# A change to a kernel

A Trainium2 kernel in Tile. Each change is traced through the code before it is run; then its result is given, and at the end why.

## The inputs

From the reference program:

~~~python
D_MODEL = 1024
BATCH = 1
SEQ = 256
DEPTH = 2
HEAD_DIM = 64
N_HEADS_MOBA = 6
N_HEADS_DIL = 6
N_HEADS_MEM = 4
D_MOBA = N_HEADS_MOBA * HEAD_DIM
D_DIL = N_HEADS_DIL * HEAD_DIM
D_MEM = N_HEADS_MEM * HEAD_DIM
D_MIX = D_MOBA + D_DIL + D_MEM
D_IN = 4 * D_MOBA + 4 * D_DIL + 2 * D_MEM
N_MEM = 256
MOBA_BLOCK = 256
MOBA_TOPK = 3
MOBA_Q_CHUNK = 32
DIL_PATTERNS = ((128, 1), (512, 4), (2048, 16))
ROPE_THETA = 10000.0
EPS = 1e-6
kernel_name = "hybrid_moba_dilated_memxattn"
_drawn_inputs = setup_inputs
def setup_inputs(seed: int = 0) -> dict:
    key = jax.random.key(seed)
    ks = jax.random.split(key, 10)
    f32 = jnp.float32
    x = jax.random.normal(ks[0], (BATCH, SEQ, D_MODEL), f32)
    mem = jax.random.normal(ks[1], (BATCH, N_MEM, D_MODEL), f32)
    norm_g = 1.0 + 0.02 * jax.random.normal(ks[2], (DEPTH, D_MODEL), f32)
    w_in = jax.random.normal(ks[3], (DEPTH, D_MODEL, D_IN), f32) * D_MODEL ** -0.5
    w_out = jax.random.normal(ks[4], (DEPTH, D_MIX, D_MODEL), f32) * (D_MIX ** -0.5) / math.sqrt(2 * DEPTH)
    mem_norm_g = 1.0 + 0.02 * jax.random.normal(ks[5], (DEPTH, D_MODEL), f32)
    w_mem_kv = jax.random.normal(ks[6], (DEPTH, D_MODEL, 2 * D_MEM), f32) * D_MODEL ** -0.5
    qk_g = 1.0 + 0.02 * jax.random.normal(ks[7], (DEPTH, 6, HEAD_DIM), f32)
    return {"x": x, "mem": mem, "norm_g": norm_g, "w_in": w_in, "w_out": w_out,
            "mem_norm_g": mem_norm_g, "w_mem_kv": w_mem_kv, "qk_g": qk_g}
def setup_inputs(seed=0):
    import zlib
    import numpy as np
    out = dict(_drawn_inputs(seed))
    spreads = {}
    factors = {'mem': 2.819, 'norm_g': 8.0, 'mem_norm_g': 8.0, 'qk_g': 8.0}
    for name, (base, spread) in spreads.items():
        noise = np.random.default_rng([zlib.crc32(name.encode()), seed]).standard_normal(out[name].shape)
        drawn = base * np.exp(spread * noise) if base else spread * noise
        out[name] = __import__('jax').numpy.asarray(drawn.astype(out[name].dtype))
    for name, factor in factors.items():
        out[name] = (out[name] * factor).astype(out[name].dtype)
    return out
~~~

## The kernel

This version passes the check below.

~~~python
from contextlib import ExitStack
import numpy as np
import concourse.bass as bass
import concourse.tile as tile
from concourse import mybir
from concourse._compat import with_exitstack
from concourse.masks import make_identity
F32 = mybir.dt.float32
F32R = mybir.dt.float32r
AF = mybir.ActivationFunctionType
ALU = mybir.AluOpType
AX = mybir.AxisListType
P = 128
T = 256
NT = T // P
D = 1024
KD = D // P
HD = 64
DEPTH = 2
EPS = 1e-6
RAW_BUFS = 3
SPLIT_BUFS = 5
SLOTS = 4
PR_BUFS = 3
PT_BUFS = 4
O_BUFS = 1
D_NORM, D_MEM, D_QK, D_SOFTMAX, D_PT, D_EVAC = 8, 1, 2.5, 5, 2.5, 4
D_FIRST_MEM, D_NEXT_MEM, D_PAIR, D_HEAD = 1, 3, 2, 1
WARM = 17
NEG = -1e30
THETA = 10000.0
C_CAUSAL, C_DIL, C_COS, C_SIN, C_END = 0, 256, 640, 768, 896
def shape_constants():
    q = np.arange(T)[:, None]
    k = np.arange(T)[None, :]
    causal = np.where(k <= q, 0.0, NEG)
    count = (k <= q) * ((q - k <= 128) * 1 + ((q - k) % 4 == 0) + ((q - k) % 16 == 0))
    dil = np.where(count > 0, np.log(np.maximum(count, 1)), NEG)
    half = HD // 2
    inv = (THETA ** (-np.arange(half) / half)).astype(np.float32)
    ang = (np.arange(T, dtype=np.float32)[:, None] * inv[None, :]).astype(np.float64)
    cos, sin = np.cos(ang), np.sin(ang)
    cos2 = np.concatenate([cos, cos], axis=1)
    sin2 = np.concatenate([-sin, sin], axis=1)
    out = np.zeros((P, C_END), np.float32)
    out[:, C_CAUSAL:C_CAUSAL + 256] = causal[P:]
    out[:, C_DIL:C_DIL + 128] = dil[:P, :P]
    out[:, C_DIL + 128:C_DIL + 384] = dil[P:]
    for t in range(NT):
        out[:, C_COS + t * HD:C_COS + (t + 1) * HD] = cos2[t * P:(t + 1) * P]
        out[:, C_SIN + t * HD:C_SIN + (t + 1) * HD] = sin2[t * P:(t + 1) * P]
    return out
@with_exitstack
def hybrid_kernel(ctx: ExitStack, tc: tile.TileContext, x, mem, mem_t, gains, w_in, w_out, w_mem_kv, qk_g, const, out):
    nc = tc.nc
    cp = ctx.enter_context(tc.tile_pool(name="cp", bufs=1))
    wp = ctx.enter_context(tc.tile_pool(name="wp", bufs=2))
    sp = ctx.enter_context(tc.tile_pool(name="sp", bufs=2))
    acc_p = ctx.enter_context(tc.tile_pool(name="acc", bufs=4, space=bass.MemoryType.PSUM))
    wk_p = ctx.enter_context(tc.tile_pool(name="wk", bufs=3, space=bass.MemoryType.PSUM))
    o_p = ctx.enter_context(tc.tile_pool(name="op", bufs=O_BUFS, space=bass.MemoryType.PSUM))
    def work():
        return wk_p.tile([P, 512], F32, tag="wk", name="wk")
    ident = cp.tile([P, P], F32, name="ident")
    make_identity(nc, ident)
    mhalf = cp.tile([P, 16], F32, name="mhalf")
    nc.vector.memset(mhalf, -0.5)
    nc.scalar.activation(cp.tile([P, 16], F32, name="table"), mhalf, AF.Square)
    pinning = [True]
    def pin(ins):
        return tc.keep_in_program_order(ins) if pinning[0] else ins
    memT = cp.tile([P, KD, T], F32, name="memT")
    mem_sb = cp.tile([P, NT, D], F32, name="mem_sb")
    x_sb = cp.tile([P, NT, D], F32, name="x_sb")
    gT = cp.tile([P, 32], F32, name="gT")
    def load_mem(k0, k1):
        pin(nc.sync.dma_start(memT[:, k0:k1], mem_t[k0 * P:k1 * P, :].rearrange("(k p) t -> p k t", p=P)))
    clock, tasks = [0.0], []
    def pe(ins, us):
        tc.keep_in_program_order(ins)
        clock[0] += us
    def mm(out, a, b, start=True, stop=True, shared=False):
        n = b.shape[-1]
        us = 0.02 if shared else max(0.107, n / 2400) if b.dtype == F32R else max(0.214, n / 600)
        pe(nc.tensor.matmul(out, a, b, start=start, stop=stop), us)
    def transpose(out, a):
        pe(nc.tensor.transpose(out, a, ident), 0.109)
    warm = o_p.tile([P, T], F32, tag="o", name="warm")
    def keep_warm(n):
        for _ in range(n):
            pe(nc.tensor.transpose(warm[:, 0:P], ident, ident), 0)
    keep_warm(WARM)
    def poll():
        for task in list(tasks):
            if task[0] <= clock[0]:
                try:
                    task[0] = next(task[1]) + clock[0]
                except StopIteration:
                    tasks.remove(task)
    def spawn(gen, delay):
        tasks.append([clock[0] + delay, gen])
    def finish(enough):
        while not enough():
            clock[0] = max(clock[0], min(t[0] for t in tasks))
            poll()
    def until(cond):
        while not cond():
            yield 0.3
    def products(groups, first, last, x_moves=False):
        for i, j in ((0, 0), (1, 0), (0, 1)):
            for acc, k, x, w in groups:
                a, b = (w[j], x[i]) if x_moves else (x[i], w[j])
                mm(acc, a, b, start=k == first and i + j == 0, stop=k == last and j == 1)
    def rsqrt(dst, ss, n, scale):
        ms = sp.tile([P, n], F32, tag="ms", name="ms", bufs=4)
        pin(nc.vector.tensor_scalar(ms, ss, scale, EPS, op0=ALU.mult, op1=ALU.add))
        pin(nc.gpsimd.tensor_tensor(dst, ms, mhalf[:, :n], op=ALU.pow))
    def row_scale(src, t, name, junk):
        ss = sp.tile([P, 1], F32, tag="ss", name="ss", bufs=4)
        pin(nc.scalar.activation(junk, src[:, t], AF.Square, accum_out=ss))
        r = sp.tile([P, 1], F32, tag=name, name=name, bufs=2)
        rsqrt(r, ss, 1, 1.0 / D)
        return r
    def xm_tiles():
        return [sp.tile([P, KD, T], F32R, tag=c, name=c, bufs=2) for c in ("xmh", "xml")]
    def transposed(src, k2, spare=False):
        ps = (o_p.tile([P, 2 * T], F32, tag="o", name="o") if spare else work()).rearrange(
            "p (a t q) -> p a t q", a=2, t=NT)
        for a in range(2):
            for t in range(NT):
                transpose(ps[:, a, t], src[:, t, (k2 + a) * P:(k2 + a + 1) * P])
        return ps.rearrange("p a t q -> p a (t q)")
    def split_x(dst, v, g, k2):
        hi, lo = dst
        for a in range(2):
            k = k2 + a
            pin(nc.scalar.activation(hi[:, k], v[:, a], AF.Copy, scale=g[:, k:k + 1]))
        for a in range(2):
            k = k2 + a
            pin(nc.vector.scalar_tensor_tensor(lo[:, k], v[:, a], g[:, k:k + 1], hi[:, k].bitcast(F32),
                                               op0=ALU.mult, op1=ALU.subtract))
    cst = cp.tile([P, C_END], F32, name="cst")
    gB = cp.tile([P, DEPTH, 6, HD], F32, name="gB")
    def load_gains(a, b):
        pin(nc.sync.dma_start(gB[:, :, a:b], bass.AP(tensor=qk_g.tensor, offset=qk_g.offset + a * HD,
                                                     ap=[[0, P], [6 * HD, DEPTH], [HD, b - a], [1, HD]])))
    def prepare_tables(l):
        tab = sp.tile([P, 4, 2, NT, HD], F32, tag="tab", name="tab", bufs=1)
        keep = tc.keep_in_program_order
        for kind in range(4):
            g = gB[:, l, kind]
            if kind % 2 == 0:
                keep(nc.gpsimd.tensor_scalar(g, g, 0.125, None, op0=ALU.mult))
            gs = g.rearrange("p (s d) -> p s d", s=2)[:, ::-1, :]
            for t in range(NT):
                keep(nc.gpsimd.tensor_tensor(tab[:, kind, 0, t], g, cst[:, C_COS + t * HD:C_COS + (t + 1) * HD],
                                             op=ALU.mult))
                keep(nc.gpsimd.tensor_tensor(
                    tab[:, kind, 1, t].rearrange("p (s d) -> p s d", s=2), gs,
                    cst[:, C_SIN + t * HD:C_SIN + (t + 1) * HD].rearrange("p (s d) -> p s d", s=2), op=ALU.mult))
        return tab
    whole = []
    def project(xs, chunk, n):
        accs = [acc_p.tile([P, 512], F32, tag="acc", name="acc")[:, :n] for _ in range(NT)]
        def steps():
            for k0, nk, w in chunk:
                if len(w) == 1:
                    for k in range(nk):
                        for t in range(NT):
                            mm(accs[t], whole[0][:, k0 + k, t * P:(t + 1) * P], w[0][:, k], start=k0 + k == 0, stop=False)
                        yield
                    continue
                for ks in [range(nk)] if pinning[0] and nk < 4 else [[k] for k in range(nk)]:
                    products([(accs[t], k0 + k, [x[:, k0 + k, t * P:(t + 1) * P] for x in xs], [p[:, k] for p in w])
                              for t in range(NT) for k in ks], 0, KD - 1)
                    yield
        return accs, steps()
    def project_t(xs, chunk, n):
        accs = [acc_p.tile([P, 512], F32, tag="acc", name="acc")[:, :T] for _ in range(n // P)]
        def steps():
            for k0, nk, w in chunk:
                for k in range(nk):
                    products([(acc, k0 + k, [x[:, k0 + k] for x in xs], [p[:, k, e * P:(e + 1) * P] for p in w])
                              for e, acc in enumerate(accs)], 0, KD - 1, x_moves=True)
                    yield
        return accs, steps()
    def run(projection):
        accs, steps = projection
        for _ in steps:
            poll()
        return accs
    def heads(v):
        return v.rearrange("p (h d) -> p h d", d=HD)
    def normed(acc, n, dst, tables):
        h = n // HD
        sq = sp.tile([P, n], F32, tag="sq", name="sq", bufs=2)
        pin(nc.scalar.activation(sq, acc, AF.Square))
        ss = sp.tile([P, h], F32, tag="hss", name="hss", bufs=4)
        pin(nc.vector.tensor_reduce(ss, heads(sq), axis=AX.X, op=ALU.add))
        rs = sp.tile([P, h], F32, tag="hrs", name="hrs", bufs=4)
        rsqrt(rs, ss, h, 1.0 / HD)
        t1 = sp.tile([P, n], F32, tag="t1", name="t1", bufs=2)
        pin(nc.vector.tensor_tensor(heads(t1), heads(acc), tables[0][:, None, :].to_broadcast([P, h, HD]),
                                    op=ALU.mult))
        if len(tables) > 1:
            t2 = sq
            half = dict(s=2, d=HD // 2)
            pin(nc.vector.tensor_tensor(t2.rearrange("p (h s d) -> p h s d", **half),
                                        acc.rearrange("p (h s d) -> p h s d", **half)[:, :, ::-1, :],
                                        tables[1].rearrange("p (s d) -> p s d", s=2)[:, None]
                                        .to_broadcast([P, h, 2, HD // 2]), op=ALU.mult))
            pin(nc.vector.tensor_tensor(t1, t1, t2, op=ALU.add))
        pin(nc.vector.tensor_tensor(heads(dst), heads(t1), rs.unsqueeze(2).to_broadcast([P, h, HD]), op=ALU.mult))
    live = dict(pr=0, pT=0, o=0, heads=0, pairs=0, s=0, t=0, v=0)
    def pair_of_heads(qn, kn, pair, masks, v, gate, ready, finished):
        ps = work()
        for t in range(NT):
            transpose(ps[:, t * P:(t + 1) * P], qn[:, t, pair * P:(pair + 1) * P])
            transpose(ps[:, 256 + t * P:256 + (t + 1) * P], kn[:, t, pair * P:(pair + 1) * P])
        qkT = sp.tile([P, 2, T], F32, tag="qkT", name="qkT", bufs=SLOTS)
        nc.scalar.copy(qkT.rearrange("p c t -> p (c t)"), ps)
        me = live["pairs"]
        live["pairs"] += 1
        yield D_QK
        yield from until(lambda: live["s"] == me and live["pr"] + 2 <= PR_BUFS)
        live["s"] += 1
        live["pr"] += 2
        scores = [work() for _ in range(2)]
        spans = [slice(0, 2 * P), slice(2 * P, 4 * P)] if masks is None else [slice(0, P), slice(P, 3 * P)]
        for t in range(NT):
            for j in range(2):
                q, k = (qkT[j * HD:(j + 1) * HD, c] for c in range(2))
                mm(scores[j][:, spans[t]], q[:, t * P:(t + 1) * P], k[:, 0:spans[t].stop - spans[t].start])
        pTs = []
        for j in range(2):
            rest = head(2 * me + j, scores[j], spans, masks, pTs)
            spawn(rest, next(rest))
        yield D_SOFTMAX
        yield from until(lambda: len(pTs) == 2)
        yield D_PT
        yield from until(lambda: live["v"] == me and live["o"] < O_BUFS and max(ready.values()) <= clock[0])
        live["v"] += 1
        live["o"] += 1
        o = o_p.tile([P, T], F32, tag="o", name="o")
        late = slice(0, T) if masks is None else slice(P, T)
        n = 2 * T if masks is None else T + P
        for t, to in ((0, slice(0, T)), (1, late)):
            for j in range(2):
                h = 2 * pair + j
                mm(o[j * HD:(j + 1) * HD, to], v[:, t, h * HD:(h + 1) * HD], pTs[j][:, t * T:n if t else T],
                   start=t == 0, stop=t == 1, shared=j)
        live["pT"] -= 2
        yield 0.6
        y = sp.tile([P, T], F32, tag="y", name="y", bufs=2)
        nc.vector.scalar_tensor_tensor(y, o, 0.5, gate[:, pair], op0=ALU.mult, op1=ALU.mult)
        live["o"] -= 1
        finished(y)
    def head(me, s, spans, masks, pTs):
        pr = sp.tile([P, 512], F32, tag="pr", name="pr", bufs=PR_BUFS)
        nm = sp.tile([P, NT], F32, tag="nm", name="nm", bufs=4)
        sums = sp.tile([P, NT], F32, tag="sums", name="sums", bufs=4)
        if masks is None:
            nc.vector.tensor_reduce(nm, s.rearrange("p (t k) -> p t k", t=NT), axis=AX.X, op=ALU.max, negate=True)
            for t in range(NT):
                nc.scalar.activation(pr[:, spans[t]], s[:, spans[t]], AF.Exp, bias=nm[:, t:t + 1],
                                     accum_out=sums[:, t:t + 1])
            blocks = [0, 2 * P, P, 3 * P]
        else:
            for t in range(NT):
                nc.vector.tensor_tensor_reduce(out=pr[:, spans[t]], in0=s[:, spans[t]], in1=masks[t], scale=-1.0,
                                               scalar=3e38, op0=ALU.add, op1=ALU.min, accum_out=nm[:, t:t + 1])
                nc.scalar.activation(pr[:, spans[t]], pr[:, spans[t]], AF.Exp, scale=-1.0, bias=nm[:, t:t + 1],
                                     accum_out=sums[:, t:t + 1])
            blocks = [0, P, 2 * P]
        rinv = sp.tile([P, NT], F32, tag="rinv", name="rinv", bufs=4)
        nc.vector.reciprocal(rinv, sums)
        for t in range(NT):
            nc.scalar.activation(pr[:, spans[t]], pr[:, spans[t]], AF.Copy, scale=rinv[:, t:t + 1])
        yield D_SOFTMAX + D_HEAD * (me % 2)
        yield from until(lambda: live["t"] == me and live["pT"] < PT_BUFS)
        live["t"] += 1
        live["pT"] += 1
        n = P * len(blocks)
        ps = work()
        for i, c in enumerate(blocks):
            transpose(ps[:, i * P:(i + 1) * P], pr[:, c:c + P])
        live["pr"] -= 1
        pT = sp.tile([P, 512], F32, tag="pT", name="pT", bufs=PT_BUFS)
        nc.scalar.copy(pT[:, :n], ps[:, :n])
        pTs.append(pT)
    in_cols = {}
    for i, name in enumerate(["aq", "ak", "av", "ag", "bq", "bk", "bv", "bg"]):
        in_cols[name] = (i * 384, 384)
    for side in "ab":
        c = in_cols[side + "g"][0]
        in_cols[side + "g0"], in_cols[side + "g1"] = (c, 256), (c + 256, 128)
    in_cols["mq"] = (3072, 256)
    in_cols["mg"] = (3328, 256)
    e_rows = {"om": (6, 2), "ob": (3, 3), "oa": (0, 3)}
    order = []
    for l in range(DEPTH):
        order += [(l, c) for c in ["mkv", "mq", "mg", "bq", "bk", "bv", "bg0", "bg1", "aq", "ak", "av", "ag0", "ag1", "om", "ob", "oa"]]
    units = []
    for i, (l, c) in enumerate(order):
        if c in e_rows:
            e0, n = e_rows[c]
            units += [(i, a, min(2, n - a), D) for a in range(0, n, 2)]
        else:
            n = 512 if c == "mkv" else in_cols[c][1]
            nk = 8 if n <= 256 else 4
            units += [(i, a, nk, n) for a in range(0, KD, nk)]
    splits = []
    for u, (i, a, nk, n) in enumerate(units):
        step = 1024 // n
        splits += [(u, b, step, n) for b in range(a, a + nk, step)]
    raws, parts, loaded = {}, {}, [0]
    def loads():
        while loaded[0] < len(units):
            u = loaded[0]
            loaded[0] += 1
            i, a, nk, n = units[u]
            l, c = order[i]
            if c == "mkv":
                src = w_mem_kv[l]
            elif c in in_cols:
                src = w_in[l][:, in_cols[c][0]:in_cols[c][0] + n]
            else:
                src = w_out[l][e_rows[c][0] * P:, :]
            raws[u] = wp.tile([P, nk, n], F32, tag="raw", name="raw", bufs=RAW_BUFS)
            step = 1 if u == 0 else 2 if u == 1 else nk
            for b in range(0, nk, step):
                e = b + step
                pin(nc.sync.dma_start(raws[u][:, b:e],
                                      src[(a + b) * P:(a + e) * P, :].rearrange("(k p) n -> p k n", p=P)))
                yield
    loading = loads()
    def load(upto):
        while loaded[0] < min(upto, len(units)):
            next(loading, None)
    def split(upto):
        for s in range(len(parts), min(upto, len(splits))):
            u, b, nk, n = splits[s]
            load(u + RAW_BUFS - 1)
            raw = raws[u][:, b - units[u][1]:b - units[u][1] + nk]
            if u == 0:
                parts[s] = (raw,)
                continue
            hi = wp.tile([P, nk, n], F32R, tag="hi", name="hi", bufs=SPLIT_BUFS)
            lo = wp.tile([P, nk, n], F32R, tag="lo", name="lo", bufs=SPLIT_BUFS)
            pin(nc.scalar.copy(hi, raw))
            pin(nc.vector.tensor_tensor(lo, raw, hi.bitcast(F32), op=ALU.subtract))
            parts[s] = (hi, lo)
    at, ahead = [0, 0], [1]
    def weights():
        i = at[0]
        at[0] += 1
        while at[1] < len(splits) and units[splits[at[1]][0]][0] == i:
            s = at[1]
            at[1] += 1
            split(s + ahead[0])
            yield splits[s][1], splits[s][2], parts[s]
    for k in range(KD):
        if k < 2 or k % 2 == 0:
            load_mem(k, k + 1 if k < 2 else k + 2)
        if k == 0:
            pin(nc.sync.dma_start(gT, gains))
        if k < 4 or k % 2 == 0:
            next(loading)
    for t in range(NT):
        pin(nc.sync.dma_start(x_sb[:, t], x[t * P:(t + 1) * P]))
    load(RAW_BUFS + 1)
    pin(nc.sync.dma_start(mem_sb, mem.rearrange("(t p) c -> p t c", p=P)))
    load_gains(4, 6)
    def normed_rows(t, xn):
        r = row_scale(x_sb, t, "r", xn[:, t])
        pin(nc.vector.tensor_scalar(xn[:, t], x_sb[:, t], r, None, op0=ALU.mult))
    def next_mem(dst, g):
        for k2 in range(0, KD, 2):
            pinning[0] = True
            split_x(dst, memT[:, k2:k2 + 2], g, k2)
            pinning[0] = False
            yield D_NEXT_MEM
    for l in range(DEPTH):
        gx = gT[:, 8 * l:8 * l + 8]
        xn = wp.tile([P, NT, D], F32, tag="raw", name="xn", bufs=RAW_BUFS)
        xs = xm_tiles()
        if l == 0:
            mem_xs = xm_tiles()
            whole.append(cp.tile([P, 4, T], F32, name="whole"))
            mkv, steps = project(mem_xs, weights(), 512)
            r_mem = []
            g = gT[:, 16:24]
            for k in range(4):
                pin(nc.vector.tensor_scalar(whole[0][:, k], memT[:, k], g[:, k:k + 1], None, op0=ALU.mult))
                next(steps)
            for k2 in (4, 6):
                split_x(mem_xs, memT[:, k2:k2 + 2], g, k2)
                split(k2 // 2 + 1)
            for t in range(NT):
                normed_rows(t, xn)
            split(SPLIT_BUFS)
            for _ in range(2):
                next(steps)
            for k2 in range(0, KD, 2):
                if k2 == 2:
                    split(SPLIT_BUFS + 1)
                split_x(xs, transposed(xn, k2, k2 == 6), gx, k2)
            mem_gain = gB[:, :, 4]
            pin(nc.gpsimd.tensor_scalar(mem_gain, mem_gain, 0.125, None, op0=ALU.mult))
            ahead[0] = SPLIT_BUFS - 1
        else:
            mkv, steps = project(mem_xs, weights(), 512)
            for t in range(NT):
                normed_rows(t, xn)
            for k in range(KD):
                next(steps)
                if k >= KD // 2:
                    split_x(xs, transposed(xn, 2 * k - KD), gx, 2 * k - KD)
        for _ in steps:
            poll()
        yT = [sp.tile([P, KD, T], F32R, tag=f"yT{i}", name=f"yT{i}", bufs=1) for i in range(2)]
        def gates(accs, dst):
            for e, acc in enumerate(accs):
                th = sp.tile([P, T], F32, tag="th", name="th", bufs=2)
                nc.scalar.activation(th, acc, AF.Tanh, scale=0.5)
                nc.vector.scalar_tensor_tensor(dst[:, e], th, 1.0, acc, op0=ALU.add, op1=ALU.mult)
        def head_tiles(n, nv):
            return [sp.tile([P, NT, n], F32, tag=c, name=c, bufs=1) for c in ("qn", "kn")] + [
                sp.tile([P, NT, nv], F32, tag="v", name="v", bufs=2),
                sp.tile([P, n // P, T], F32, tag="gate", name="gate", bufs=2)]
        done = set()
        def finished(y, e, yT=yT, done=done):
            done.add(e)
            nc.scalar.copy(yT[0][:, e], y)
            nc.vector.tensor_tensor(yT[1][:, e], y, yT[0][:, e].bitcast(F32), op=ALU.subtract)
        def start_heads(pairs, e0, qn, kn, masks, v, gate, ready, delay=D_NORM):
            for pair in range(pairs):
                spawn(pair_of_heads(qn, kn, pair, masks, v, gate, ready,
                                    lambda y, e=e0 + pair: finished(y, e)), delay + D_PAIR * pair)
        qn, kn, kv, gate = head_tiles(256, 512)
        v = kv[:, :, 256:512]
        ready = dict(gate=1e9)
        mq, steps = project(xs, weights(), 256)
        for i, _ in enumerate(steps):
            poll()
            if i == 0:
                for t in range(NT):
                    pin(nc.scalar.activation(kv[:, t], mkv[t], AF.Copy, **(dict(scale=r_mem[t]) if r_mem else {})))
            if i == 3 and l == 0:
                mem_junk = sp.tile([P, D], F32, tag="v", name="mem_junk", bufs=2)
                r_mem.append(row_scale(mem_sb, 0, "rmem", mem_junk))
        for t, acc in enumerate(mq):
            normed(acc, 256, qn[:, t], [gB[:, l, 4]])
        if l == 0:
            r_mem.append(row_scale(mem_sb, 1, "rmem", mem_junk))
            pin(nc.sync.dma_start(cst, const))
            load_gains(0, 4)
        for t in range(NT):
            if l == 0:
                pin(nc.scalar.activation(kv[:, t], kv[:, t], AF.Copy, scale=r_mem[t]))
            normed(kv[:, t, 0:256], 256, kn[:, t], [gB[:, l, 5]])
        pinning[0] = False
        start_heads(2, 6, qn, kn, None, v, gate, ready, D_NORM + D_MEM)
        tab = prepare_tables(l)
        gates(run(project_t(xs, weights(), 256)), gate)
        ready["gate"] = clock[0] + D_EVAC
        for kind, e0 in ((2, 3), (0, 0)):
            if kind == 2:
                masks = [cst[:, C_DIL:C_DIL + 128], cst[:, C_DIL + 128:C_DIL + 384]]
            else:
                masks = [cst[:, C_CAUSAL + 128:C_CAUSAL + 256], cst[:, C_CAUSAL:C_CAUSAL + 256]]
            if l + 1 < DEPTH and kind == 2:
                mem_xs = xm_tiles()
                spawn(next_mem(mem_xs, gT[:, 24 + 8 * l:32 + 8 * l]), D_FIRST_MEM)
            qn, kn, v, gate = head_tiles(384, 384)
            ready = dict(v=1e9, gate=1e9)
            for i, dst in ((0, qn), (1, kn)):
                for t, acc in enumerate(run(project(xs, weights(), 384))):
                    normed(acc, 384, dst[:, t], (tab[:, kind + i, 0, t], tab[:, kind + i, 1, t]))
            start_heads(3, e0, qn, kn, masks, v, gate, ready)
            for t, acc in enumerate(run(project(xs, weights(), 384))):
                nc.scalar.copy(v[:, t], acc)
            ready["v"] = clock[0] + D_EVAC
            gates(run(project_t(xs, weights(), 256)), gate[:, 0:2])
            gates(run(project_t(xs, weights(), 128)), gate[:, 2:3])
            ready["gate"] = clock[0] + D_EVAC
        whole_banks = [(t, c, 512) for t in range(NT) for c in (0, 512)]
        banks = {}
        last = []
        def out_products(e, w, t, c, n):
            half = c // 512
            products([(banks[t, half][:, c % 512:c % 512 + n], e, [y[:, e, t * P:(t + 1) * P] for y in yT],
                       [p[:, 0, c:c + n] for p in w])], 6, 2)
        for c in ("om", "ob", "oa"):
            for k, _, w in weights():
                e = e_rows[c][0] + k
                finish(lambda: e in done)
                if c == "om" and k == 0:
                    banks = {(t, half): acc_p.tile([P, 512], F32, tag="acc", name="acc")
                             for t in range(NT) for half in range(2)}
                if e in (1, 2):
                    last.append((e, w))
                    continue
                for part in whole_banks:
                    out_products(e, w, *part)
                    poll()
        for t, c, n in whole_banks:
            for e, w in last:
                out_products(e, w, t, c, n)
            step = n // 2 if l == DEPTH - 1 and (t, c) == whole_banks[-1][:2] else n
            for a in range(c, c + n, step):
                cols = slice(a, a + step)
                nc.vector.tensor_tensor(x_sb[:, t, cols], banks[t, c // 512][:, a % 512:a % 512 + step],
                                        x_sb[:, t, cols], op=ALU.add)
                if l == DEPTH - 1:
                    nc.sync.dma_start(out[t * P:(t + 1) * P, cols], x_sb[:, t, cols])
def kernel(**inputs):
    import concourse.bacc as _bacc
    from concourse.bass_utils import run_bass_kernel_spmd as _run
    nc = _bacc.Bacc("TRN2", target_bir_lowering=False, num_devices=1)
    arrays, args = {}, []
    def give(name, a):
        a = np.ascontiguousarray(a)
        arrays[f"in_{name}_dram"] = a
        args.append(nc.dram_tensor(f"in_{name}_dram", a.shape, mybir.dt.from_np(a.dtype), kind="ExternalInput").ap())
    for name in ("x", "mem"):
        give(name, np.asarray(inputs[name])[0])
    give("mem_t", np.asarray(inputs["mem"])[0].T)
    give("gains", np.concatenate([np.asarray(inputs[n]).reshape(-1, P) for n in ("norm_g", "mem_norm_g")]).T)
    for name in ("w_in", "w_out", "w_mem_kv", "qk_g"):
        give(name, np.asarray(inputs[name]))
    give("const", shape_constants())
    args.append(nc.dram_tensor("out_0_dram", (T, D), F32, kind="ExternalOutput").ap())
    with tile.TileContext(nc) as tc:
        hybrid_kernel(tc, *args)
    r = _run(nc, [arrays], core_ids=[0])
    return np.asarray(r.results[0]["out_0_dram"]).reshape(1, T, D)
~~~

## The check

Each version is built for the chip and then run in the instruction-level simulator with its race detector on. The run must end, and the outputs must be finite and agree with the reference within bounds. A version can fail by a data race, a semaphore race, a deadlock, NaN or inf, wrong values, a read of memory that it has not written, or a refusal by the build. The simulator fills memory that was never written with NaN and refuses most reads of bytes that still belong to an earlier tile. Tile gives a tile its slot at its first write; tiles of one tag take their slots in the order in which the code first writes them, while other ready work may be reordered; a deadlock over slots is found when the kernel is built.

## Change 1, to the kernel above

~~~diff
--- before.py
+++ after.py
@@ -65,7 +65,6 @@
     make_identity(nc, ident)
     mhalf = cp.tile([P, 16], F32, name="mhalf")
     nc.vector.memset(mhalf, -0.5)
-    nc.scalar.activation(cp.tile([P, 16], F32, name="table"), mhalf, AF.Square)
     pinning = [True]
     def pin(ins):
         return tc.keep_in_program_order(ins) if pinning[0] else ins
@@ -330,8 +329,9 @@
             step = 1 if u == 0 else 2 if u == 1 else nk
             for b in range(0, nk, step):
                 e = b + step
-                pin(nc.sync.dma_start(raws[u][:, b:e],
-                                      src[(a + b) * P:(a + e) * P, :].rearrange("(k p) n -> p k n", p=P)))
+                queue = nc.scalar if u < 2 else nc.sync
+                pin(queue.dma_start(raws[u][:, b:e],
+                                    src[(a + b) * P:(a + e) * P, :].rearrange("(k p) n -> p k n", p=P)))
                 yield
     loading = loads()
     def load(upto):
@@ -359,15 +359,17 @@
             at[1] += 1
             split(s + ahead[0])
             yield splits[s][1], splits[s][2], parts[s]
-    for k in range(KD):
-        if k < 2 or k % 2 == 0:
-            load_mem(k, k + 1 if k < 2 else k + 2)
-        if k == 0:
-            pin(nc.sync.dma_start(gT, gains))
-        if k < 4 or k % 2 == 0:
-            next(loading)
+    load(2)
+    next(loading)
+    nc.scalar.activation(cp.tile([P, 16], F32, name="table"), mhalf, AF.Square)
+    load_mem(0, 1)
+    pin(nc.sync.dma_start(gT, gains))
+    load_mem(1, 2)
+    load_mem(2, 4)
     for t in range(NT):
         pin(nc.sync.dma_start(x_sb[:, t], x[t * P:(t + 1) * P]))
+        load_mem(4 + 2 * t, 6 + 2 * t)
+    first_xn = wp.tile([P, NT, D], F32, tag="raw", name="xn", bufs=RAW_BUFS)
     load(RAW_BUFS + 1)
     pin(nc.sync.dma_start(mem_sb, mem.rearrange("(t p) c -> p t c", p=P)))
     load_gains(4, 6)
@@ -382,7 +384,7 @@
             yield D_NEXT_MEM
     for l in range(DEPTH):
         gx = gT[:, 8 * l:8 * l + 8]
-        xn = wp.tile([P, NT, D], F32, tag="raw", name="xn", bufs=RAW_BUFS)
+        xn = wp.tile([P, NT, D], F32, tag="raw", name="xn", bufs=RAW_BUFS) if l else first_xn
         xs = xm_tiles()
         if l == 0:
             mem_xs = xm_tiles()
@@ -393,18 +395,17 @@
             for k in range(4):
                 pin(nc.vector.tensor_scalar(whole[0][:, k], memT[:, k], g[:, k:k + 1], None, op0=ALU.mult))
                 next(steps)
-            for k2 in (4, 6):
+            for t, k2 in enumerate((4, 6)):
+                normed_rows(t, xn)
                 split_x(mem_xs, memT[:, k2:k2 + 2], g, k2)
                 split(k2 // 2 + 1)
-            for t in range(NT):
-                normed_rows(t, xn)
-            split(SPLIT_BUFS)
-            for _ in range(2):
-                next(steps)
-            for k2 in range(0, KD, 2):
-                if k2 == 2:
-                    split(SPLIT_BUFS + 1)
-                split_x(xs, transposed(xn, k2, k2 == 6), gx, k2)
+            next(steps)
+            turned = [transposed(xn, k2, k2 == 6) for k2 in range(0, KD, 2)]
+            next(steps)
+            for k2, v in zip(range(0, KD, 2), turned):
+                split_x(xs, v, gx, k2)
+                if k2 < 4:
+                    split(SPLIT_BUFS + k2 // 2)
             mem_gain = gB[:, :, 4]
             pin(nc.gpsimd.tensor_scalar(mem_gain, mem_gain, 0.125, None, op0=ALU.mult))
             ahead[0] = SPLIT_BUFS - 1
~~~

### Trace

**Step 1. The hunks.**
- H1 removes the early `table` activation on ScalarE.
- H2 issues the weight DMAs of units 0 and 1 from `nc.scalar`; they write `raws[u]`, tag `raw`, 3 slots.
- H3 reorders the prologue loads, re-adds `table`, and creates `first_xn` (tag `raw`) before `load(RAW_BUFS + 1)`.
- H4 makes layer 0 use `first_xn` as `xn`.
- H5 moves `normed_rows` ahead of each `split_x(mem_xs, ...)` and traces four `transposed` calls (three `wk` banks, one `o` bank) before any `split_x(xs, ...)`. It also moves `split(5)` and `split(6)`.

**Step 2. H1 and H2.** `mhalf` is memset before `table` reads it. The ScalarE DMAs are fp32 to fp32, DRAM to SBUF. The Trainium skill, "DMA: Bandwidth & Descriptors", treats a plain DMA from ACT as HWDGE, like one from SP, so the operand is legal.

**Step 3. The generator in H3.** Layer 0's units are: u0 and u1 = mkv k0-3 and k4-7; u2 = mq; u3 = mg; u4 = bq k0-3.
- Splits s0, s1 belong to u0, s2, s3 to u1, s4, s5 to u2, and s6, s7 to u3.
- `load(2)` issues u0's four DMAs and u1's first. `next(loading)` issues u1's second.
- `load(4)` issues u2, then u3.
- `load_mem` covers k 0, 1, 2-3, 4-5 and 6-7, so all of `memT` is loaded, and `gT` and both `x_sb` halves are loaded before they are read.

**Step 4. First-write order of tag `raw`.** Slots come at first write, so creating `first_xn` earlier changes nothing by itself. The code writes raw0, raw1, raw2, raw3, and then `xn` through `activation(junk, src[:, t], AF.Square, ...)` in `normed_rows(0, xn)`. No other load comes in between, since `split(1)` and `split(2)` call at most `load(2)`.
- raw0 to raw2 fill the three slots.
- raw3 needs the first release and `xn` needs the second.
- raw0 is read only by the 8 whole-fp32 matmuls of k0-3. They depend on `whole[0]`, which is written before `normed_rows`, so raw0 is released and its slot goes to raw3.

**Step 5. Who can supply the second release?**
- raw1 is released after `pin(nc.scalar.copy(hi, raw))` and the vector subtract, for both s2 and s3.
- raw2 needs s4 and s5, and raw3 needs s6 and s7.
- In the passing code, `split(3)` and `split(4)` copy s2 and s3 before `normed_rows`. raw1 is then free by the time ScalarE reaches the Square into `xn`.

**Step 6. Are s2 or s3 traced before the new `normed_rows(0, xn)`?** `ahead[0]` is 1.
- The four `next(steps)` calls yield once per k inside s0 and s1. They pull `weights()` twice, as `split(1)` and `split(2)`, and both splits have `u == 0` and copy nothing.
- After the fourth yield the generator has not yet asked for s2.
- The loop now runs: t=0 `normed_rows(0)`, `split_x(4)`, `split(3)` (s2); then t=1 `normed_rows(1)`, `split_x(6)`, `split(4)` (s3).
- The pinned ScalarE order is: Square→xn[:,0], two Copies, copy s2, Square→xn[:,1], two Copies, copy s3.
- The pinned VectorE order likewise puts `tensor_scalar(xn[:, 0], ...)` ahead of the s2 subtract.
- `pinning[0]` is True throughout, since it is first set False just before `start_heads`.

**Step 7. The cycle.**
- The Square into `xn[:, 0]` waits for a `raw` slot.
- The slot can come only from raw1, raw2 or raw3, whose readers include the `nc.scalar.copy(hi, raw)` of s2 and later. All of these are pinned on ScalarE after that Square.
- The definition of `keep_in_program_order` is not printed. Its name and its use in `pin` and `pe` indicate that pinned instructions keep their traced order.

Could `xn` take raw0's slot ahead of raw3? Tiles of one tag are first written in code order, and raw3's DMA comes in the prologue, so it could not. All three slots are held by tiles whose release needs instructions ordered behind the waiting Square.

**Step 8. Does the `first_xn` placement rescue it?** It stands between the x loads and `load(RAW_BUFS + 1)`, which suggests an intent to give `xn` the third slot before raw2. That would need allocation at the `tile()` call. Allocation follows the first write, so raw2 takes the third slot and `xn` remains fifth.

**Step 9. The rest of H5.**
- `turned` takes three `work()` tiles (`wk` bufs 3) and one `o` tile. `warm` has only TensorE accessors, which finish early. Four banks cover four tiles.
- The `next(steps)` between them writes only `acc` banks. With `pinning[0] and nk < 4`, each split is one step, so the two calls consume s2 and s3.
- `hi`/`lo` have 5 slots, and s2 to s5 use four.
- `xmh`/`xml` have 2 slots, for `mem_xs` and `xs`. Each k of `xs` is written by `split_x` before the mq projection reads it.
- The trailing `for _ in steps` ends `weights()` at s4.

No second fault appears here.

**Step 10. DMA issue on ScalarE.** The six DMAs of u0 and u1 take fresh slots and wait on no slot release, so no slot wait of theirs blocks later ScalarE work. On `nc.sync`, raw3's DMA waits on raw0's release, with `mem_sb` and `load_gains(4, 6)` pinned behind it. The whole matmuls need neither, so that wait resolves.

**Step 11. Weighing.** One fault is found, and it holds on every schedule that respects the pinning. `xn` is the fifth `raw` tile written and needs raw1's slot, while raw1's readers s2 and s3 now follow the first write of `xn` on ScalarE and VectorE. No data path or space change competes with it. The remaining doubt is the exact strength of `keep_in_program_order`. The forecast is a slot deadlock, reported when the kernel is built.

Verdict before the run: it deadlocks (chance of passing: 7 in 100).

### Result

The version deadlocked.

~~~text
DeadlockException: Deadlock detected!
Tile xn_122 (needed by I-149, InstActivation from kernel.py::119) is waiting for a slot of tag 'raw' of pool 'wp' (bufs=3); all of that tag's slots are held by raw_109, raw_123, raw_125.
If the tiles on a line above must be live at the same time, raise bufs= for their tag or give some of them another tag.
  line 535, in kernel: with tile.TileContext(nc) as tc:
~~~

## Trying a fix

Step 7 of the trace found this fault: the message's xn_122, wanted by ScalarE's Square I-149, waits on raw_109, raw_123, raw_125, which are its raw1, raw2, raw3. The repair must write `xn` before `load(RAW_BUFS + 1)`, giving it the third slot that `first_xn` intended.

~~~diff
--- before.py
+++ after.py
@@ -371,5 +371,4 @@
         load_mem(4 + 2 * t, 6 + 2 * t)
     first_xn = wp.tile([P, NT, D], F32, tag="raw", name="xn", bufs=RAW_BUFS)
-    load(RAW_BUFS + 1)
     pin(nc.sync.dma_start(mem_sb, mem.rearrange("(t p) c -> p t c", p=P)))
     load_gains(4, 6)
@@ -398,4 +397,5 @@
             for t, k2 in enumerate((4, 6)):
                 normed_rows(t, xn)
+                load(RAW_BUFS + 1)
                 split_x(mem_xs, memT[:, k2:k2 + 2], g, k2)
                 split(k2 // 2 + 1)
~~~

First writes become raw0, raw1, `xn`, raw2, raw3, so the Square takes a fresh third slot. raw2 takes the slot freed by the whole matmuls; raw3 waits for raw1 or `xn`, and its wait sits on `nc.sync`, off ScalarE. The second `load` call does nothing, and no space is added. The remaining risk is a fault hidden behind the deadlock, in the four `turned` banks or the DMAs on ScalarE; the orders recounted show none. Chance of passing: 88 in 100.

The patched version passed the check.

The run shows that writing `xn` before `load(RAW_BUFS + 1)` is enough, and that no second fault stops the check. The word "must" in the try is too strong: the kernel before the change writes `xn` after that call and passes, because there the last uses of `raw1` stand ahead of the Square; the patched version was not run on a chip. The patch cures the slot cycle and keeps the reordered `normed_rows`. It gives up an early place in the queue: the DMAs of units 2 and 3 now follow `mem_sb` and `load_gains(4, 6)` on `nc.sync`.

## Why change 1 failed

The rule is the check's: a tile gets its slot at its first write, and tiles of one tag are first written in code order. The original kernel also wrote `xn` fifth under tag `raw`, but `split(3)` and `split(4)` were traced before `normed_rows`. Unit 1's readers therefore stood ahead of the Square and could free a slot for it.

On a chip. The build stops while the instructions are being ordered, so no program exists and nothing reaches a chip.

The trace in hindsight. Steps 6 and 7 decided it, and they hold: the Square into `xn[:, 0]` precedes the copies of s2 and s3 on ScalarE.

Step 5 says too much of the passing code. There the copy of s3 comes just before the Square on ScalarE, and the subtract that also reads `raw1` needs that copy's result, so `raw1` need not be free when ScalarE reaches the Square. What counts is that this subtract does not wait for the Square.

Step 7 rested on the unprinted `keep_in_program_order`; the deadlock agrees with its reading that the copies were not moved ahead of the Square. Step 8 guessed at intent, but its allocation claim is borne out: `xn_122` is numbered below `raw_123` and `raw_125` and still has no slot. The patched version makes the write order match the place of `first_xn`. It keeps the rest of the change and passes, which agrees with step 9 finding no second fault.

To carry over. When a change moves the first write of a tile that shares a pool tag, list the tag's tiles in first-write order and find which release the moved tile needs. Then check that no use which must end before that release waits for the write, whether through an engine's pinned order or through data that passes between engines.
